# A change to a kernel

A Trainium2 kernel in Tile. Each change is traced through the code before it is run; then its result is given, and at the end why.

## The inputs

From the reference program:

~~~python
D_MODEL = 1024
BATCH = 1
SEQ = 512
DEPTH = 1
N_MEM = 256
MEM_HEADS = 4
MEM_HEAD_DIM = 128
MEM_WIDTH = MEM_HEADS * MEM_HEAD_DIM
D_RNN = 3 * D_MODEL // 4
LRU_BLOCK = 64
N_LRU_BLOCKS = D_RNN // LRU_BLOCK
CONV_WIDTH = 4
LRU_C = 8.0
DIL_GROUPS = ((128, 1), (512, 4), (2048, 16))
N_DIL_GROUPS = len(DIL_GROUPS)
HEADS_PER_GROUP = 4
DIL_HEAD_DIM = 64
N_DIL_HEADS = N_DIL_GROUPS * HEADS_PER_GROUP
DIL_QKV_WIDTH = 3 * N_DIL_HEADS * DIL_HEAD_DIM
DIL_OUT_WIDTH = HEADS_PER_GROUP * DIL_HEAD_DIM
NUM_BUCKETS = 32
MAX_DISTANCE = 2048
N_BRANCHES = 3
D_FF = 4 * D_MODEL
EPS = 1e-6
NEG = -1e30
SPLITS = (D_RNN, 2 * D_RNN, 2 * D_RNN + DIL_QKV_WIDTH, 2 * D_RNN + DIL_QKV_WIDTH + MEM_WIDTH)
D_IN = 2 * D_RNN + DIL_QKV_WIDTH + MEM_WIDTH + N_BRANCHES * D_MODEL
kernel_name = "hybrid_rglru_dilated_attn_memxattn_block"
_drawn_inputs = setup_inputs
def setup_inputs(seed: int = 0) -> dict:
    key = jax.random.key(seed)
    ks = jax.random.split(key, 24)
    f32 = jnp.float32
    def nrm(k, shape, fan_in):
        return jax.random.normal(k, shape, f32) * (fan_in ** -0.5)
    def gain(k, n):
        return 1.0 + 0.05 * jax.random.normal(k, (n,), f32)
    u = jax.random.uniform(ks[11], (D_RNN,), f32, 0.9, 0.999)
    sig = u ** (1.0 / LRU_C)
    lam = jnp.log(sig) - jnp.log1p(-sig)
    return {
        "x": jax.random.normal(ks[0], (BATCH, SEQ, D_MODEL), f32),
        "mem": jax.random.normal(ks[1], (BATCH, N_MEM, D_MODEL), f32),
        "g_mix": gain(ks[2], D_MODEL),
        "w_in": nrm(ks[3], (D_MODEL, D_IN), D_MODEL),
        "b_gate": 0.01 * jax.random.normal(ks[4], (N_BRANCHES * D_MODEL,), f32),
        "conv_w": nrm(ks[5], (CONV_WIDTH, D_RNN), CONV_WIDTH),
        "conv_b": 0.01 * jax.random.normal(ks[6], (D_RNN,), f32),
        "w_rg_a": nrm(ks[7], (N_LRU_BLOCKS, LRU_BLOCK, LRU_BLOCK), LRU_BLOCK),
        "b_rg_a": 0.01 * jax.random.normal(ks[8], (D_RNN,), f32),
        "w_rg_x": nrm(ks[9], (N_LRU_BLOCKS, LRU_BLOCK, LRU_BLOCK), LRU_BLOCK),
        "b_rg_x": 0.01 * jax.random.normal(ks[10], (D_RNN,), f32),
        "lru_lambda": lam,
        "w_lru_out": nrm(ks[12], (D_RNN, D_MODEL), D_RNN),
        "rel_bias": 0.1 * jax.random.normal(ks[13], (NUM_BUCKETS, N_DIL_HEADS), f32),
        "w_dil_out": nrm(ks[14], (DIL_OUT_WIDTH, D_MODEL), DIL_OUT_WIDTH),
        "g_mem": gain(ks[15], D_MODEL),
        "w_mem_kv": nrm(ks[16], (D_MODEL, 2 * MEM_WIDTH), D_MODEL),
        "w_mem_out": nrm(ks[17], (MEM_WIDTH, D_MODEL), MEM_WIDTH),
        "w_out": nrm(ks[18], (D_MODEL, D_MODEL), D_MODEL),
        "g_mlp": gain(ks[19], D_MODEL),
        "w_mlp_in": nrm(ks[20], (D_MODEL, D_FF), D_MODEL),
        "w_mlp_out": nrm(ks[21], (D_FF, D_MODEL), D_FF),
        "g_final": gain(ks[22], D_MODEL),
    }
def setup_inputs(seed=0):
    import zlib
    import numpy as np
    out = dict(_drawn_inputs(seed))
    spreads = {}
    factors = {'g_mix': 2.949,
     'b_gate': 23.781,
     'conv_b': 3.254,
     'b_rg_a': 64.0,
     'b_rg_x': 57.903,
     'rel_bias': 6.605,
     'g_mem': 8.0,
     'g_mlp': 4.768}
    for name, (base, spread) in spreads.items():
        noise = np.random.default_rng([zlib.crc32(name.encode()), seed]).standard_normal(out[name].shape)
        drawn = base * np.exp(spread * noise) if base else spread * noise
        out[name] = __import__('jax').numpy.asarray(drawn.astype(out[name].dtype))
    for name, factor in factors.items():
        out[name] = (out[name] * factor).astype(out[name].dtype)
    return out
~~~

## The kernel

This version passes the check below. Parts that the changes do not touch are left out, as marked.

~~~python
import math
from contextlib import ExitStack
import numpy as np
import concourse.bass as bass
import concourse.tile as tile
from concourse import mybir
from concourse._compat import with_exitstack
from concourse.masks import make_identity
F32 = mybir.dt.float32
F32R = mybir.dt.float32r
AF = mybir.ActivationFunctionType
ALU = mybir.AluOpType
AX = mybir.AxisListType
P = 128
S = 512
D = 1024
KT = D // P
NT = S // P
D_RNN = 768
NC_LRU = D_RNN // P
D_FF = 4096
N_MEM = 256
HPG = 4
HD = 64
EPS = 1e-6
NEG = -1e30
O_LRU = 0
O_GELU = D_RNN
O_Q = 2 * D_RNN
O_K = O_Q + 768
O_V = O_K + 768
O_QM = O_V + 768
O_G = O_QM + 512
NUM_BUCKETS = 32
MAX_DISTANCE = 2048
def _bucket(dist):
    max_exact = NUM_BUCKETS // 2
    df = np.maximum(dist, 1).astype(np.float32)
    large = max_exact + (np.log(df / np.float32(max_exact)) / np.float32(math.log(MAX_DISTANCE / max_exact))
                         * np.float32(NUM_BUCKETS - max_exact)).astype(np.int32)
    large = np.minimum(large, NUM_BUCKETS - 1)
    return np.where(dist < max_exact, dist, large)
# ... lines 43 to 62 left out
def _head_select():
    s = np.zeros((HPG, 2, P), np.float32)
    for hp in range(2):
        for p in range(P):
            s[2 * hp + p // HD, hp, p] = 1.0
    return s
class _Engine:
    def __init__(self, tc, eng):
        self.tc, self.eng, self.pin = tc, eng, False
    def __getattr__(self, name):
        fn = getattr(self.eng, name)
        def call(*a, **k):
            r = fn(*a, **k)
            if self.pin:
                self.tc.keep_in_program_order(r)
            return r
        return call
class _Interleave:
    def __init__(self):
        self.t = 0.0
        self.side = []
    def add(self, gen, delay=0.0):
        self.side.append([self.t + delay, gen])
    def _poll(self):
        again = True
        while again:
            again = False
            for e in list(self.side):
                if e[0] <= self.t:
                    again = True
                    try:
                        e[0] = self.t + next(e[1])
                    except StopIteration:
                        self.side.remove(e)
    def tick(self, us):
        self.t += us
        self._poll()
    def until(self, done):
        while not done():
            self.t = max(self.t, min(e[0] for e in self.side))
            self._poll()
    def drain(self):
        self.until(lambda: not self.side)
@with_exitstack
def hybrid_block(ctx: ExitStack, tc: tile.TileContext, x, mem, g_mix, w_in, b_gate, conv_w, conv_b,
# ... lines 108 to 110 left out
    V, A, G = (_Engine(tc, e) for e in (nc.vector, nc.scalar, nc.gpsimd))
    PE = nc.tensor
    sch = _Interleave()
    cst = ctx.enter_context(tc.tile_pool(name="cst", bufs=1))
    big = ctx.enter_context(tc.tile_pool(name="big", bufs=1))
    sm = ctx.enter_context(tc.tile_pool(name="sm", bufs=1, side="right"))
    sm.tile([P, 40], F32, name="pad")
    wp = ctx.enter_context(tc.tile_pool(name="wp", bufs=1, side="right"))
    mid_ctx = ctx.enter_context(ExitStack())
    mid = mid_ctx.enter_context(tc.tile_pool(name="mid", bufs=1))
    pp = ctx.enter_context(tc.tile_pool(name="pp", bufs=8, space=bass.MemoryType.PSUM))
    dp = ctx.enter_context(tc.tile_pool(name="dp", bufs=1, space=bass.MemoryType.DRAM))
    def psum():
        return pp.tile([P, 512], F32, name="ps", tag="ps")
    def f(t):
        return t.bitcast(F32)
    def split_w(src, n1, n2, lo_eng=None):
        hi = wp.tile([P, n1, n2], F32R, name="whi", tag="whi", bufs=4)
        A.activation(hi, src, AF.Copy)
        lo = wp.tile([P, n1, n2], F32R, name="wlo", tag="wlo", bufs=4)
        (lo_eng or V).tensor_sub(lo, src, f(hi))
        return hi, lo
    def raw_tile(n1, n2):
        return wp.tile([P, n1, n2], F32, name="raw", tag="raw", bufs=2)
    def cols(w, c0, n, k0=0, nk=None):
        nk = (w.shape[0] // P) if nk is None else nk
        return w[k0 * P:(k0 + nk) * P, c0:c0 + n].rearrange("(k p) n -> p k n", p=P)
    def slab(parts):
        raw = raw_tile(KT, 256)
        if parts[0][0] is parts[1][0] and parts[0][1] + P == parts[1][1]:
            nc.sync.dma_start(raw, cols(parts[0][0], parts[0][1], 256))
        else:
            for i, (w, c0) in enumerate(parts):
                nc.sync.dma_start(raw[:, :, i * P:(i + 1) * P], cols(w, c0, P))
        return [split_w(raw[:, :, i * P:(i + 1) * P], KT, P) for i in range(len(parts))]
    def mm3(ps, w, act, nk, k0=0, us=0.648):
        whi, wlo = w
        for k in range(nk):
            ah, al = act(k)
            PE.matmul(ps, whi[:, k0 + k, :], ah, start=k == 0, stop=False)
            PE.matmul(ps, whi[:, k0 + k, :], al, start=False, stop=False)
            PE.matmul(ps, wlo[:, k0 + k, :], ah, start=False, stop=k == nk - 1)
            if k % 2 == 1 and k < nk - 1:
                sch.tick(2 * us)
    ident = cst.tile([P, P], F32, name="ident")
    make_identity(nc, ident)
    nhalf = cst.tile([P, 1], F32, name="nhalf")
    V.memset(nhalf, -0.5)
    hT = (big.tile([P, KT, S], F32R, name="hT_hi", tag="hT_hi"),
          big.tile([P, KT, S], F32R, name="hT_lo", tag="hT_lo"))
    def rstd(xt, sq, tag):
        ss = sm.tile([P, 1], F32, name="ss", tag="ss" + tag, bufs=2)
        A.activation(sq, xt, AF.Square, accum_out=ss)
        return rstd_of(ss, tag)
    def rstd_of(ss, tag):
        ms = sm.tile([P, 1], F32, name="ms", tag="ms" + tag, bufs=2)
        V.tensor_scalar(ms, ss, 1.0 / D, EPS, op0=ALU.mult, op1=ALU.add)
        rs = sm.tile([P, 1], F32, name="rs", tag="rs" + tag, bufs=2)
        G.tensor_tensor(rs, ms, nhalf, op=ALU.pow)
        return rs
    def norm(xt, hn, gb, tag):
        rs = rstd(xt, hn, tag)
        V.scalar_tensor_tensor(hn, xt, rs, gb, op0=ALU.mult, op1=ALU.mult)
    def transp(hn, dst, t):
        for half in range(2):
            ps = psum()
            for k in range(4):
                c = half * 4 + k
                PE.transpose(ps[:, k * P:(k + 1) * P], hn[:, c * P:(c + 1) * P], ident)
            pv = ps.rearrange("p (k n) -> p k n", k=4)
            hv = dst[0][:, half * 4:half * 4 + 4, t * P:(t + 1) * P]
            A.activation(hv, pv, AF.Copy)
            V.tensor_sub(dst[1][:, half * 4:half * 4 + 4, t * P:(t + 1) * P], pv, f(hv))
    def bcast(dst, g):
        nc.sync.dma_start(dst, bass.AP(tensor=g.tensor, offset=g.offset, ap=[[0, P], [1, D]]))
    def half_proj(items, act, evac, mid):
        pss = [psum() for _ in items]
        for half in range(2):
            sl = slice(half * 256, half * 256 + 256)
            for ps, (whi, wlo) in zip(pss, items):
                for k in range(KT):
                    ah, al = act[0][:, k, sl], act[1][:, k, sl]
                    PE.matmul(ps[:, sl], whi[:, k, :], ah, start=k == 0, stop=False)
                    PE.matmul(ps[:, sl], whi[:, k, :], al, start=False, stop=False)
            for ps, (whi, wlo) in zip(pss, items):
                for k in range(KT):
                    PE.matmul(ps[:, sl], wlo[:, k, :], act[0][:, k, sl], start=False, stop=k == KT - 1)
            if half == 0:
                mid()
        for i, ps in enumerate(pss):
            evac(i, ps)
    xr = x.rearrange("o (t p) d -> p (o t) d", p=P)
    vec = cst.tile([P, 72], F32, name="vec")
    vh = cst.tile([P, 72], F32, name="vh")
    hs = cst.tile([HPG, 2, P], F32R, name="hs")
    T0 = mid.tile([P, HPG, 256], F32, name="T0")
    T12 = mid.tile([P, HPG, 2, P], F32, name="T12")
    st_ctx = ctx.enter_context(ExitStack())
    st = st_ctx.enter_context(tc.tile_pool(name="start", bufs=1))
    xs = [st.tile([P, D], F32, name=f"x{t}") for t in range(NT)]
    gb = st.tile([P, D], F32, name="gb")
# ... lines 212 to 222 left out
    V.pin = A.pin = G.pin = True
    hns = [st.tile([P, D], F32, name="hn", bufs=2) for t in range(2)]
    rs = [rstd(xs[t], hns[t], "x") for t in range(2)]
    for t in range(2):
        V.scalar_tensor_tensor(hns[t], xs[t], rs[t], gb, op0=ALU.mult, op1=ALU.mult)
# ... lines 228 to 231 left out
    hns += [st.tile([P, D], F32, name="hn", bufs=2) for t in range(2)]
# ... lines 233 to 235 left out
    V.scalar_tensor_tensor(hns[3], xs[3], rs3, gb, op0=ALU.mult, op1=ALU.mult)
    vrow = st.tile([72, P], F32, name="vrow")
# ... lines 238 to 241 left out
    oh = st.tile([NUM_BUCKETS + 1, 3, 384], F32, name="oh")
    nc.sync.dma_start(oh, onehot)
    rb = st.tile([NUM_BUCKETS + 1, 12], F32, name="rb")
    V.memset(rb, NEG)
    nc.sync.dma_start(rb[0:NUM_BUCKETS], rel_bias)
    hsr = st.tile([HPG, 2, P], F32, name="hsr")
    nc.sync.dma_start(hsr, headsel)
    def hmov(k):
        return hT[0][:, k, :], hT[1][:, k, :]
    ylru = {}
    lpool = {}
    def t512(name, bufs=1, dt=F32):
        return lpool["p"].tile([P, S], dt, name=name, bufs=bufs)
    def lru_x(c, px):
        xl = lpool["p"].tile([P, 640], F32, name="xl", bufs=2)[:, 0:S + 3]
# ... lines 257 to 268 left out
    def lru_gelu(c, pg):
        gl = t512("gl", 3)
        A.activation(gl, pg, AF.Copy)
        u = t512("u")
        A.activation(u, gl, AF.Square)
        V.tensor_scalar(u, u, 0.044715, 1.0, op0=ALU.mult, op1=ALU.add)
        V.tensor_mul(u, u, gl)
        A.activation(u, u, AF.Tanh, scale=math.sqrt(2.0 / math.pi))
        V.scalar_tensor_tensor(gl, u, 1.0, gl, op0=ALU.add, op1=ALU.mult)
        return gl
# ... lines 279 to 287 left out
        A.activation(tt, pr, AF.Tanh, bias=vh[:, 30 + c:31 + c], scale=0.5)
        ti = t512("ti")
        A.activation(ti, pi, AF.Tanh, bias=vh[:, 36 + c:37 + c], scale=0.5)
        V.scalar_tensor_tensor(xc, ti, 1.0, xc, op0=ALU.add, op1=ALU.mult)
        rc = t512("rc", 1)
        A.activation(rc, tt, AF.Exp, bias=nsp[:, c:c + 1], scale=nsp[:, c:c + 1])
        A.activation(tt, tt, AF.Tanh, bias=sp2[:, c:c + 1], scale=sp2[:, c:c + 1])
        return tt, ti, rc
    def lru_scan(c, tt, e_, rc, bx, gl):
        V.tensor_scalar(rc, rc, 0.5, 0.5, op0=ALU.mult, op1=ALU.add)
        V.scalar_tensor_tensor(e_, tt, 1.0, rc, op0=ALU.add, op1=ALU.mult)
        V.scalar_tensor_tensor(rc, e_, 2.0, rc, op0=ALU.subtract, op1=ALU.mult, reverse0=True)
        sq = t512("sq", 1)
        A.activation(sq, tt, AF.Sqrt)
        V.scalar_tensor_tensor(tt, tt, 1.0, rc, op0=ALU.subtract, op1=ALU.mult, reverse0=True)
        V.tensor_mul(sq, sq, rc)
        V.tensor_mul(sq, sq, bx)
        V.tensor_tensor_scan(rc, tt, sq, 0.0, op0=ALU.mult, op1=ALU.add)
        V.scalar_tensor_tensor(gl, gl, 0.5, rc, op0=ALU.mult, op1=ALU.mult)
        y = big.tile([P, 2, S], F32R, name="y", tag="y4", bufs=6)
# ... lines 308 to 311 left out
    def start_rest():
        for t in (2, 3):
            transp(hns[t], hT, t)
    def small_consts():
        ps = psum()
        PE.transpose(ps[:, 0:72], vrow, ident[:72, :72])
        V.tensor_copy(vec, ps[:, 0:72])
        V.tensor_scalar(vh, vec, 0.5, None, op0=ALU.mult)
        bvec = st.tile([HPG, 3, 384], F32, name="bvec")
# ... lines 321 to 326 left out
        bd = dp.tile([HPG, 3, 384], F32, name="bd")
        G.dma_start(bd, bvec)
        bw = dp.tile([P, n_], F32, name="bw")
# ... lines 330 to 333 left out
    first = {}
    half_proj(first_w, hT, lambda i, ps: first.__setitem__(i, ps), start_rest)
    small_consts()
    V.pin = A.pin = G.pin = False
    st_ctx.close()
    sp2 = cst.tile([P, NC_LRU], F32, name="sp2")
    nsp = cst.tile([P, NC_LRU], F32, name="nsp")
    lam = vec[:, 42:48]
    def tiny(name):
        return sm.tile([P, NC_LRU], F32, name=name)
# ... lines 344 to 346 left out
        V.tensor_tensor(ab, ng, lam, op=ALU.max)
        A.activation(ee, ab, AF.Exp, scale=-1.0)
        V.tensor_scalar(zz, ee, 2.0, None, op0=ALU.add)
# ... lines 350 to 357 left out
        V.tensor_scalar(ng, ng, 0.0, 2.0, op0=ALU.max, op1=ALU.mult)
        V.scalar_tensor_tensor(sp2, acc, 4.0, ng, op0=ALU.mult, op1=ALU.add)
        V.tensor_scalar(nsp, sp2, -2.0, None, op0=ALU.mult)
    lru_ctx = ctx.enter_context(ExitStack())
    lpool["p"] = lru_ctx.enter_context(tc.tile_pool(name="lru", bufs=1))
    def lru_side(c, s_, gl):
        yield 14.0
        g_ = lru_gate(c, *s_, rg_hi, rg_lo)
        yield 0.5
        lru_scan(c, *g_, s_[0], gl)
# ... lines 368 to 390 left out
    rg_hi = lpool["p"].tile([P, 2 * NC_LRU, P], F32R, name="rg_hi")
    rg_lo = lpool["p"].tile([P, 2 * NC_LRU, P], F32R, name="rg_lo")
    A.activation(rg_hi, rg_raw, AF.Copy)
    V.tensor_sub(rg_lo, rg_raw, f(rg_hi))
    def q2k(name, dt=F32):
        return mid.tile([P, S], dt, name=name, tag="q", bufs=12)
# ... lines 397 to 412 left out
    def v_proj(g):
        vt = mid.tile([P, 4, 256], F32, name="vt", tag="V", bufs=4)
        raw = raw_tile(KT, 256)
        nc.sync.dma_start(raw, cols(w_in, O_V + g * 256, 256))
        ws = [split_w(raw[:, i * 4:(i + 1) * 4, :], 4, 256) for i in range(2)]
# ... lines 418 to 430 left out
        vd = dp.tile([S, 256], F32, name=f"vd{g}")
        G.dma_start(vd.rearrange("(t p) d -> p t d", p=P), vt)
        vr = mid.tile([P, 4, 256], F32, name="vr", tag="V", bufs=4)
        G.dma_start(vr, vd.rearrange("(i r) d -> i r d", r=4))
        return vr
    def vtile(name):
        return mid.tile([P, D], F32, name=name, tag="V", bufs=4)
# ... lines 438 to 445 left out
        V.scalar_tensor_tensor(mn[t], mn[t], mrs[t], gbmem, op0=ALU.mult, op1=ALU.mult)
    q0 = qk_proj(0, "q")
    lru_in(1)
    k0 = qk_proj(0, "k")
# ... lines 450 to 460 left out
    ap_ = at_ctx.enter_context(tc.tile_pool(name="att", bufs=1))
    def pr_tile(shape, name="pr"):
        return ap_.tile(shape, F32, name=name, tag="pr", bufs=3)
    def pT_tile(shape, name="pT", dt=F32):
        return ap_.tile(shape, dt, name=name, tag="pT", bufs=4)
    mT = (ap_.tile([P, KT, N_MEM], F32R, name="mT_hi", tag="mT_hi"),
          ap_.tile([P, KT, N_MEM], F32R, name="mT_lo", tag="mT_lo"))
    def mem_T():
        for t in range(2):
            transp(mn[t], mT, t)
            sch.t += 0.9
            yield 1.5
    def softmax_stats(sc, mz, i):
        V.tensor_reduce(mz[:, 0, i, :], sc, axis=AX.X, op=ALU.max)
        nm = sm.tile([P, HPG], F32, name="nm", tag="nm", bufs=3)
        V.tensor_scalar(nm, mz[:, 0, i, :], -1.0, None, op0=ALU.mult)
        for h in range(HPG):
            A.activation(sc[:, h, :], sc[:, h, :], AF.Exp, bias=nm[:, h:h + 1],
                         accum_out=mz[:, 1, i, h:h + 1])
    def hrow(tl, h, sl):
        e = h % 2
        return tl[h // 2][e * HD:(e + 1) * HD, sl]
    def p_T(groups):
        res = []
        for i, four in enumerate(groups):
            ps = psum()
            for j, s_ in enumerate(four):
                PE.transpose(ps[:, j * P:(j + 1) * P], s_, ident)
            t_ = pT_tile([P, 4, P])
            pv = ps.rearrange("p (j n) -> p j n", j=4)
            if i % 2:
                V.tensor_copy(t_, pv)
            else:
                A.activation(t_, pv, AF.Copy)
            res.append(t_)
            sch.t += 0.45
        return res
    mzA = sm.tile([P, 2, 4, HPG], F32, name="mzA")
    mzB = sm.tile([P, 2, 4, HPG], F32, name="mzB")
    oAs, oBs = [], []
    def scores_a(b):
        pr = pr_tile([P, HPG, 256])
        j0 = 0 if b else P
        pvs = [psum().rearrange("p (h n) -> p h n", h=2) for _ in range(2)]
        for h in range(HPG):
            PE.matmul(pvs[h % 2][:, h // 2, j0:], hrow(q0, h, slice(b * P, (b + 1) * P)),
                      hrow(k0, h, slice((b - 1) * P + j0, (b + 1) * P)), start=True, stop=True)
        for e in range(2):
            V.tensor_add(pr[:, e::2, j0:], pvs[e][:, :, j0:], T0[:, e::2, j0:])
        softmax_stats(pr[:, :, j0:], mzA, b)
        sch.t += 1.7
        return pr
    def av_out(dst, view, terms):
        ps = psum()
        for h in range(HPG):
            for i, (pt, vv) in enumerate(terms):
                PE.matmul(ps[(h % 2) * HD:(h % 2 + 1) * HD, (h // 2) * P:(h // 2 + 1) * P],
                          vv[:, h * HD:(h + 1) * HD], pt[:, h, :], start=i == 0, stop=i == len(terms) - 1)
        for hp in range(2):
            A.activation(view(dst[hp]), ps[:, hp * P:(hp + 1) * P], AF.Copy)
        sch.t += 1.0 * len(terms)
    def side_a():
        for hp in range(2):
            oAs.append(q2k("oA"))
        pr = scores_a(0)
        yield 2.0
        for b in range(4):
            nxt = scores_a(b + 1) if b < 3 else None
            yield 4.0
            halves = (1,) if b == 0 else (0, 1)
            pts = p_T([[pr[:, h, hf * P:(hf + 1) * P] for h in range(HPG)] for hf in halves])
            yield 3.0
            av_out(oAs, lambda t_: t_[:, b * P:(b + 1) * P],
                   [(pts[i], v0[:, b - 1 + hf, :]) for i, hf in enumerate(halves)])
            pr = nxt
            yield 1.0
    def scores_b(r):
        pr = pr_tile([P, HPG, 2, P])
        sl = slice(r * P, (r + 1) * P)
        pvs = [psum().rearrange("p (h g n) -> p h g n", h=2, g=2) for _ in range(2)]
        for g, (qq, kk) in enumerate(((q1, k1), (q2, k2))):
            for h in range(HPG):
                PE.matmul(pvs[h % 2][:, h // 2, g, :], hrow(qq, h, sl), hrow(kk, h, sl), start=True, stop=True)
        for e in range(2):
            V.tensor_add(pr[:, e::2], pvs[e], T12[:, e::2])
        softmax_stats(pr.rearrange("p h g n -> p h (g n)"), mzB, r)
        sch.t += 1.7
        return pr
    def stats_T(mz, permute):
        st_ = pr_tile([HPG, 2, S], "stT")
        for w in range(2):
            ps = psum()
            for i in range(4):
                PE.transpose(ps[0:HPG, i * P:(i + 1) * P], mz[:, w, i, :], ident)
            if permute:
                V.tensor_copy(st_[:, w].rearrange("p (i r) -> p r i", r=4),
                              ps[0:HPG].rearrange("p (r i) -> p r i", r=4))
            else:
                V.tensor_copy(st_[:, w], ps[0:HPG])
        sch.t += 0.9
        return st_
    odil = {}
    def side_b():
        for hp in range(2):
            oBs.append(q2k("oB"))
        pr = scores_b(0)
        yield 2.0
        for r in range(4):
            nxt = scores_b(r + 1) if r < 3 else None
            yield 4.0
            pts = p_T([[pr[:, h, g, :] for h in range(HPG)] for g in range(2)])
            yield 3.0
            av_out(oBs, lambda t_: t_.rearrange("p (i r) -> p r i", r=4)[:, r, :],
                   [(pts[0], v1[:, r, :]), (pts[1], v2[:, r, :])])
            pr = nxt
            yield 1.0
        sA = stats_T(mzA, False)
        sB = stats_T(mzB, True)
        M = pT_tile([HPG, S], "M")
        V.tensor_tensor(M, sA[:, 0], sB[:, 0], op=ALU.max)
        for s_ in (sA, sB):
            V.tensor_sub(s_[:, 0], s_[:, 0], M)
            A.activation(s_[:, 0], s_[:, 0], AF.Exp)
            V.tensor_mul(s_[:, 1], s_[:, 1], s_[:, 0])
        V.tensor_add(M, sA[:, 1], sB[:, 1])
        V.reciprocal(M, M)
        cf = []
        for s_ in (sA, sB):
            V.tensor_mul(s_[:, 0], s_[:, 0], M)
            ch, cl = pT_tile([HPG, S], "cfh", F32R), pT_tile([HPG, S], "cfl", F32R)
            A.activation(ch, s_[:, 0], AF.Copy)
            V.tensor_sub(cl, s_[:, 0], f(ch))
            cf.append((ch, cl))
        yield 15.0
        for hp in range(2):
            for (ch, cl), o_ in zip(cf, (oAs[hp], oBs[hp])):
                ps = psum()
                PE.matmul(ps, hs[:, hp, :], ch, start=True, stop=False)
                PE.matmul(ps, hs[:, hp, :], cl, start=False, stop=True)
# ... lines 600 to 607 left out
    def side_all():
        yield from mem_T()
        yield from side_a()
        while "b" not in have:
            yield 1.0
        yield from side_b()
        while "m" not in have:
            yield 1.0
        yield from side_mem()
    sch.add(side_all(), 6.0)
    k2 = qk_proj(2, "k")
    v1 = v_proj(1)
    v2 = v_proj(2)
    have.add("b")
    km = []
    for s_ in range(2):
        for w in slab([(w_mem_kv, s_ * 256), (w_mem_kv, s_ * 256 + P)]):
            ps = psum()
            mm3(ps[:, 0:N_MEM], w, lambda k: (mT[0][:, k, :], mT[1][:, k, :]), KT, us=0.324)
            t_ = ap_.tile([P, 2, N_MEM], F32R, name="km", bufs=4)
            A.activation(t_[:, 0], ps[:, 0:N_MEM], AF.Copy)
            V.tensor_sub(t_[:, 1], ps[:, 0:N_MEM], f(t_[:, 0]))
            km.append(t_)
            sch.tick(0.65)
    vps = [psum(), psum()]
    for kh in range(2):
        raw = raw_tile(4, 512)
        nc.sync.dma_start(raw, cols(w_mem_kv, 512, 512, kh * 4, 4))
        for kk in range(2):
            hi, lo = split_w(raw[:, kk * 2:kk * 2 + 2, :], 2, 512)
            for j in range(2):
                k = kh * 4 + kk * 2 + j
                for mc in range(2):
                    ah, al = (mT[i][:, k, mc * P:(mc + 1) * P] for i in range(2))
                    PE.matmul(vps[mc], ah, hi[:, j, :], start=k == 0, stop=False)
                    PE.matmul(vps[mc], ah, lo[:, j, :], start=False, stop=False)
                    PE.matmul(vps[mc], al, hi[:, j, :], start=False, stop=k == KT - 1)
                sch.tick(1.3)
    vm = []
    for mc in range(2):
        t_ = ap_.tile([P, 2, 512], F32R, name="vm", bufs=2)
        A.activation(t_[:, 0], vps[mc], AF.Copy)
        V.tensor_sub(t_[:, 1], vps[mc], f(t_[:, 0]))
        vm.append(t_)
    qmh = ap_.tile([P, 4, S], F32R, name="qmh", tag="mT_hi")
    qml = ap_.tile([P, 4, S], F32R, name="qml", tag="mT_lo")
    for s_ in range(2):
        for e, w in enumerate(slab([(w_in, O_QM + s_ * 256), (w_in, O_QM + s_ * 256 + P)])):
            ps = psum()
            mm3(ps, w, hmov, KT)
            A.activation(qmh[:, 2 * s_ + e], ps, AF.Copy)
            V.tensor_sub(qml[:, 2 * s_ + e], ps, f(qmh[:, 2 * s_ + e]))
            sch.tick(1.3)
    omem = {}
    mscale = 1.0 / math.sqrt(128.0)
    def mem_scores(h):
        pr = pr_tile([P, NT, N_MEM], "prm")
        mx = sm.tile([P, NT], F32, name="mx", bufs=2)
        zz = sm.tile([P, NT], F32, name="zm", bufs=2)
        for th in range(2):
            ps = psum().rearrange("p (t n) -> p t n", t=2)
            for i in range(2):
                t = 2 * th + i
                sl = slice(t * P, (t + 1) * P)
                PE.matmul(ps[:, i, :], qmh[:, h, sl], km[h][:, 0], start=True, stop=False)
                PE.matmul(ps[:, i, :], qmh[:, h, sl], km[h][:, 1], start=False, stop=False)
                PE.matmul(ps[:, i, :], qml[:, h, sl], km[h][:, 0], start=False, stop=True)
            m_ = mx[:, 2 * th:2 * th + 2]
            V.tensor_reduce(m_, ps, axis=AX.X, op=ALU.max)
            V.tensor_scalar(m_, m_, -mscale, None, op0=ALU.mult)
            for i in range(2):
                t = 2 * th + i
                A.activation(pr[:, t, :], ps[:, i, :], AF.Exp, bias=mx[:, t:t + 1], scale=mscale,
                             accum_out=zz[:, t:t + 1])
        V.reciprocal(zz, zz)
        for t in range(NT):
            V.tensor_scalar(pr[:, t, :], pr[:, t, :], zz[:, t:t + 1], None, op0=ALU.mult)
        sch.t += 1.8
        return pr
    def side_mem():
        pr = mem_scores(0)
        yield 2.0
        for h in range(4):
            nxt = mem_scores(h + 1) if h < 3 else None
            yield 4.0
            pts = []
            for mc in range(2):
                ps = psum()
                for t in range(NT):
                    PE.transpose(ps[:, t * P:(t + 1) * P], pr[:, t, mc * P:(mc + 1) * P], ident)
                th, tl = pT_tile([P, S], "pTh", F32R), pT_tile([P, S], "pTl", F32R)
                A.activation(th, ps, AF.Copy)
                V.tensor_sub(tl, ps, f(th))
                pts.append((th, tl))
                sch.t += 0.45
            yield 3.5
            ps = psum()
            for mc in range(2):
                hsl = slice(h * P, (h + 1) * P)
                PE.matmul(ps, vm[mc][:, 0, hsl], pts[mc][0], start=mc == 0, stop=False)
                PE.matmul(ps, vm[mc][:, 0, hsl], pts[mc][1], start=False, stop=False)
# ... lines 709 to 713 left out
            omem[h] = (oh_, ol_)
            pr = nxt
            yield 1.0
    have.add("m")
    branches = (ylru, odil, omem)
    merged = {}
    def pair_m():
        return mid.tile([P, 2, S], F32, name="m", tag="V", bufs=4)
    def pair_gate(c2, b):
        tg = mid.tile([P, 2, S], F32, name="tg", tag="V", bufs=4)
        for e, w in enumerate(slab([(w_in, O_G + b * D + c2 * 256), (w_in, O_G + b * D + c2 * 256 + P)])):
            c = 2 * c2 + e
            ps = psum()
            mm3(ps, w, hmov, KT)
            A.activation(tg[:, e], ps, AF.Tanh, bias=vh[:, 48 + 8 * b + c:49 + 8 * b + c], scale=0.5)
            sch.tick(1.3)
        return tg
    def pair_y(c2, b, w, k0, n, tg, m):
        if b == 1:
            sch.until(lambda: len(odil) == 2)
        for e in range(2):
            ps = psum()
            mm3(ps, w[e], lambda k: branches[b][k], n, k0=k0)
            if b == 0:
                V.scalar_tensor_tensor(m[:, e], tg[:, e], 1.0, ps, op0=ALU.add, op1=ALU.mult)
            else:
                V.scalar_tensor_tensor(tg[:, e], tg[:, e], 1.0, ps, op0=ALU.add, op1=ALU.mult)
                V.tensor_add(m[:, e], m[:, e], tg[:, e])
            sch.tick(1.3)
    def w_branch(c2):
        raw = raw_tile(KT, 256)
        nc.sync.dma_start(raw[:, 0:6], cols(w_lru_out, c2 * 256, 256))
        nc.sync.dma_start(raw[:, 6:8], cols(w_dil_out, c2 * 256, 256))
        return [split_w(raw[:, :, e * P:(e + 1) * P], KT, P) for e in range(2)]
    def w_mem(c2):
        raw = raw_tile(4, 256)
        nc.sync.dma_start(raw, cols(w_mem_out, c2 * 256, 256))
        return [split_w(raw[:, :, e * P:(e + 1) * P], 4, P) for e in range(2)]
    def pair_lru_dil(c2):
        m = pair_m()
        tg0 = pair_gate(c2, 0)
        tg1 = pair_gate(c2, 1)
        w = w_branch(c2)
        pair_y(c2, 0, w, 0, 6, tg0, m)
        pair_y(c2, 1, w, 6, 2, tg1, m)
        return m
    def pair_mem(c2, m, act_tile):
        tg = pair_gate(c2, 2)
        pair_y(c2, 2, w_mem(c2), 0, 4, tg, m)
        for e in range(2):
            t_ = act_tile("mrg")
            A.activation(t_[:, 0], m[:, e], AF.Copy, scale=0.5)
            V.scalar_tensor_tensor(t_[:, 1], m[:, e], 0.5, f(t_[:, 0]), op0=ALU.mult, op1=ALU.subtract)
            merged[2 * c2 + e] = (t_[:, 0], t_[:, 1])
# ... lines 768 to 771 left out
    ep = ctx.enter_context(tc.tile_pool(name="ep", bufs=1, side="right"))
    mg_ctx = ctx.enter_context(ExitStack())
    mg = mg_ctx.enter_context(tc.tile_pool(name="mg", bufs=1, side="right"))
    def act_tile(name):
        return mg.tile([P, 2, S], F32R, name=name, bufs=8)
    pair_mem(0, m0, act_tile)
    pair_mem(1, m1, act_tile)
    for c2 in (2, 3):
        pair_mem(c2, pair_lru_dil(c2), act_tile)
    x2 = {}
    gbm = ep.tile([P, D], F32, name="gbmlp", tag="gain")
    bcast(gbm, g_mlp)
    hmT = []
    def out_w(w, nh, k0):
        ws = []
        for kh in range(2):
            raw = raw_tile(4, 512)
            nc.sync.dma_start(raw, cols(w, nh * 512, 512, k0 + kh * 4, 4))
            ws += [split_w(raw[:, kk * 2:kk * 2 + 2, :], 2, 512) for kk in range(2)]
        return ws
    def out_step(ps, ws, act, t, k, c0=0, c1=512):
        hi, lo = (w[:, :, c0:c1] for w in ws[k // 2])
        ah, al = act[k]
        sl = slice(t * P, (t + 1) * P)
        PE.matmul(ps, ah[:, sl], hi[:, k % 2, :], start=k == 0, stop=False)
        PE.matmul(ps, ah[:, sl], lo[:, k % 2, :], start=False, stop=False)
        PE.matmul(ps, al[:, sl], hi[:, k % 2, :], start=False, stop=k == KT - 1)
    def x2_add(t, nh, ps):
        v = x2[t][:, nh * 512:(nh + 1) * 512]
        V.tensor_add(v, v, ps)
    for t in range(NT):
        x2[t] = big.tile([P, D], F32, name="x2", tag="y4", bufs=6)
        nc.sync.dma_start(x2[t], xr[:, t])
    ws = out_w(w_out, 0, 0)
    acc = [psum() for _ in range(NT)]
    for k in range(KT):
        for t in range(NT):
            out_step(acc[t], ws, merged, t, k)
    for t in range(NT):
        x2_add(t, 0, acc[t])
    ws = out_w(w_out, 1, 0)
    hn = {}
    for t in range(NT):
        ps = psum()
        for k in range(KT):
            out_step(ps, ws, merged, t, k)
        x2_add(t, 1, ps)
        hn[t] = ep.tile([P, D], F32, name="hnx", bufs=2)
        norm(x2[t], hn[t], gbm, "h")
        if t == 0:
            hmT = (big.tile([P, KT, S], F32R, name="hmT_hi", tag="hT_hi"),
                   big.tile([P, KT, S], F32R, name="hmT_lo", tag="hT_lo"))
        else:
            transp(hn[t - 1], hmT, t - 1)
    mid_ctx.close()
    mg_ctx.close()
    ml = ctx.enter_context(tc.tile_pool(name="ml", bufs=1, reuse_waits="tile"))
    def hmmov(k):
        return hmT[0][:, k, :], hmT[1][:, k, :]
    outr = out.rearrange("o (t p) d -> p (o t) d", p=P)
    gbf = ep.tile([P, D], F32, name="gbf", tag="gain")
    bcast(gbf, g_final)
    class Product7:
        def __init__(self, w, k0):
            self.w, self.k0, self.b, self.n = w, k0, {}, 0
        def load(self, kh, nh):
            b = self.b[kh, nh] = ml.tile([P, 4, 512], F32, name="wq", tag=f"wq{kh}{nh}")
            nc.sync.dma_start(b, cols(self.w, nh * 512, 512, self.k0 + kh * 4, 4))
        def stationary(self, src):
            i, self.n = self.n, self.n + 1
            def tl(name):
                if i % 3 == 2:
                    return big.tile([P, 4, 256], F32R, name=name, tag="y4", bufs=6)
                return ml.tile([P, 4, 256], F32R, name=name, tag="s", bufs=4)
            hi, lo = tl("shi"), tl("slo")
            A.activation(hi, src, AF.Copy)
            V.tensor_sub(lo, src, f(hi))
            return hi, lo
        def moving(self, src):
            return [split_w(src[:, 2 * i:2 * i + 2, :], 2, 512) for i in range(2)]
        def sums(self):
            return ml.tile([P, 4, 256], F32, name="u", bufs=2)
        def prep(self, p, sq):
            b11 = self.b[0, 0]
            a11, a21 = (sq[0][:, :, h * 256:(h + 1) * 256] for h in range(2))
            if p == 1:
                return self.stationary(a11), self.moving(b11)
            b12, b21, b22 = (self.b[k] for k in ((0, 1), (1, 0), (1, 1)))
            a12, a22 = (sq[1][:, :, h * 256:(h + 1) * 256] for h in range(2))
            if p == 5:
                self.u = self.sums()
                V.tensor_sub(self.u, a21, a22)
                V.tensor_add(b11, b11, b12)
                return self.stationary(self.u), self.moving(b11)
            if p == 6:
                u, self.u = self.u, self.sums()
                V.tensor_sub(self.u, u, a11)
                V.tensor_add(b11, b11, b22)
                return self.stationary(self.u), self.moving(b11)
            if p == 7:
                V.tensor_sub(a11, a11, a21)
                V.tensor_add(b12, b12, b22)
                return self.stationary(a11), self.moving(b12)
            if p == 4:
                V.tensor_add(b11, b11, b21)
                return self.stationary(a22), self.moving(b11)
            if p == 3:
                V.tensor_add(self.u, self.u, a12)
                return self.stationary(self.u), self.moving(b22)
            return self.stationary(a12), self.moving(b21)
        STEPS = ((1, "x", True, (0, 0), 1), (5, "z", True, (1, 1), 1), (6, "x", False, (0, 1), -1),
                 (7, "x", False, (1, 1), -1), (4, "x", False, (1, 0), 1), (3, "z", False, (0, 1), 1),
                 (2, "y", True, (0, 0), 1))
        def run(self, first, sq, done, free):
            ps = {}
            cur = first
            for n, (p, bank, opens, (th, nh), sign) in enumerate(self.STEPS):
                nxt = self.prep(self.STEPS[n + 1][0], sq) if n < 6 else None
                if n < 6:
                    free(self.STEPS[n + 1][0])
                (ah, al), ws = cur
                for e in range(2):
                    t = 2 * th + e
                    if opens:
                        ps[bank, e] = psum()
                    for c0, c1 in ((0, 512),) if n < 6 or e == 0 or done is None else ((0, 256), (256, 512)):
                        o = ps[bank, e][:, c0:c1]
                        for k in range(4):
                            hi, lo = (w[:, k % 2, c0:c1] for w in ws[k // 2])
                            sl = slice(e * P, (e + 1) * P)
                            more = {"skip_group_check": not opens}
                            PE.matmul(o, ah[:, k, sl], hi, start=opens and k == 0, stop=False, **more)
                            PE.matmul(o, ah[:, k, sl], lo, start=False, stop=False, **more)
                            PE.matmul(o, al[:, k, sl], hi, start=False, stop=k == 3, **more)
                        v = x2[t][:, nh * 512 + c0:nh * 512 + c1]
                        (V.tensor_add if sign > 0 else V.tensor_sub)(v, v, o)
                        if done is not None and p in (2, 3, 7, 4):
                            done(t, nh, c0, c1)
                cur = nxt
                yield
    ss0 = {}
    def final(t, nh, c0, c1):
        v = x2[t][:, nh * 512 + c0:nh * 512 + c1]
        if t not in ss0:
            ss0[t] = sm.tile([P, 1], F32, name=f"ss0_{t}")
            jk = ep.tile([P, 512], F32, name="jk", tag="hnx", bufs=2)
            A.activation(jk, v, AF.Square, accum_out=ss0[t])
            V.tensor_scalar(ss0[t], ss0[t], 1.0 / D, EPS, op0=ALU.mult, op1=ALU.add)
            G.tensor_tensor(v, v, gbf[:, nh * 512:(nh + 1) * 512], op=ALU.mult)
            return
        if c0 == 0:
            outs[t] = ep.tile([P, D], F32, name="hnx", bufs=2)
        o_ = outs[t]
        s1 = sm.tile([P, 1], F32, name="s1", bufs=4)
        A.activation(o_[:, nh * 512 + c0:nh * 512 + c1], v, AF.Square, accum_out=s1)
        V.scalar_tensor_tensor(ss0[t], s1, 1.0 / D, ss0[t], op0=ALU.mult, op1=ALU.add)
        if c1 < 512:
            return
        rs = sm.tile([P, 1], F32, name="rsf", bufs=2)
        G.tensor_tensor(rs, ss0[t], nhalf, op=ALU.pow)
        f0, l0 = (1 - nh) * 512, nh * 512
        A.activation(o_[:, f0:f0 + 512], x2[t][:, f0:f0 + 512], AF.Copy, scale=rs)
        nc.sync.dma_start(outr[:, t, f0:f0 + 512], o_[:, f0:f0 + 512])
        V.scalar_tensor_tensor(o_[:, l0:l0 + 512], x2[t][:, l0:l0 + 512], rs, gbf[:, l0:l0 + 512],
                               op0=ALU.mult, op1=ALU.mult)
        nc.sync.dma_start(outr[:, t, l0:l0 + 512], o_[:, l0:l0 + 512])
    outs = {}
    sqs = [[] for _ in range(4)]
    prods = [Product7(w_mlp_out, q * 8) for q in range(4)]
    firsts = {}
    FREE = {7: (0, 1), 4: (0, 0), 3: (1, 1), 2: (1, 0)}
    def mlp_in(q):
        sq = sqs[q]
        def mlp_evac(n, ps):
            if n % 4 == 0:
                sq.append(ml.tile([P, 4, S], F32, name="sq", bufs=4))
            v = sq[n // 4][:, n % 4, :]
            A.activation(v, ps, AF.Relu)
            V.tensor_mul(v, v, v)
        for s_ in range(4):
            c0 = q * 1024 + s_ * 256
            ws = slab([(w_mlp_in, c0), (w_mlp_in, c0 + P)])
            if q == 0 and s_ == 0:
                half_proj(ws, hmT, mlp_evac, lambda: transp(hn[3], hmT, 3))
                yield
                yield
                continue
            for e, w in enumerate(ws):
                ps = psum()
                mm3(ps, w, hmmov, KT)
                mlp_evac(2 * s_ + e, ps)
                if (s_, e) == (2, 1):
                    firsts[q] = prods[q].prep(1, sq)
                yield
    for n, _ in enumerate(mlp_in(0)):
        if n in (1, 3, 4, 5):
            prods[0].load(*((0, 0), (0, 1), (1, 1), (1, 0))[(1, 3, 4, 5).index(n)])
    for q in range(4):
        ins = mlp_in(q + 1) if q < 3 else iter(())
        def free(p):
            if q < 3 and p in FREE:
                prods[q + 1].load(*FREE[p])
        for _ in prods[q].run(firsts[q], sqs[q], final if q == 3 else None, free):
            next(ins, None)
        next(ins, None)
_INS = ["x", "mem", "g_mix", "w_in", "b_gate", "conv_w", "conv_b", "w_rg_a", "b_rg_a", "w_rg_x", "b_rg_x",
        "lru_lambda", "w_lru_out", "rel_bias", "w_dil_out", "g_mem", "w_mem_kv", "w_mem_out", "w_out",
        "g_mlp", "w_mlp_in", "w_mlp_out", "g_final"]
_OUTS = [((1, 512, 1024), "float32")]
def kernel(**inputs):
    import concourse.bacc as _bacc
    from concourse.bass_utils import run_bass_kernel_spmd as _run
    nc = _bacc.Bacc("TRN2", target_bir_lowering=False, num_devices=1)
    arrays, args = {}, []
    consts = {"onehot": _bucket_onehots(), "headsel": _head_select()}
    for name in _INS + list(consts):
        a = np.ascontiguousarray(consts[name] if name in consts else inputs[name])
        arrays[f"in_{name}_dram"] = a
        args.append(nc.dram_tensor(f"in_{name}_dram", a.shape, mybir.dt.from_np(a.dtype), kind="ExternalInput").ap())
    for i, (shape, dtype) in enumerate(_OUTS):
        dt = mybir.dt.from_np(np.dtype(dtype))
        args.append(nc.dram_tensor(f"out_{i}_dram", shape, dt, kind="ExternalOutput").ap())
    with tile.TileContext(nc) as tc:
        hybrid_block(tc, *args)
    r = _run(nc, [arrays], core_ids=[0])
    return r.results[0]["out_0_dram"]
~~~

## The check

Each version is built for the chip and then run in the instruction-level simulator with its race detector on. The run must end, and the outputs must be finite and agree with the reference within bounds. A version can fail by a data race, a semaphore race, a deadlock, NaN or inf, wrong values, a read of memory that it has not written, or a refusal by the build. The simulator fills memory that was never written with NaN and refuses most reads of bytes that still belong to an earlier tile. Tile gives a tile its slot at its first write; tiles of one tag take their slots in the order in which the code first writes them, while other ready work may be reordered; a deadlock over slots is found when the kernel is built. The race detector takes semaphore waits and drains, with what follows from them, as order. Queue order serves between TensorE's matmuls and transposes, except in the row-tile case below; on another engine it does not order a compute instruction's write after an earlier compute instruction's read, whatever the distance. It also counts as data races, when nothing orders them, two engines on one PSUM bank and 32-partition quadrant, reads included; two matmuls from different row tiles of one tiling mode into one bank and quadrant; and two Pool instructions in which different Q7 cores both read or both write the same 16 partitions, the cores being counted from each operand's start partition. A wait on an engine's compute instruction covers its earlier compute instructions. Most reads of SBUF or PSUM bytes last written under another tensor's name are refused, padding included.

## Change 1, to the kernel above

~~~diff
--- before.py
+++ after.py
@@ -833,7 +833,7 @@
     bcast(gbf, g_final)
     class Product7:
         def __init__(self, w, k0):
-            self.w, self.k0, self.b, self.n = w, k0, {}, 0
+            self.w, self.k0, self.b, self.ps, self.n = w, k0, {}, {}, 0
         def load(self, kh, nh):
             b = self.b[kh, nh] = ml.tile([P, 4, 512], F32, name="wq", tag=f"wq{kh}{nh}")
             nc.sync.dma_start(b, cols(self.w, nh * 512, 512, self.k0 + kh * 4, 4))
@@ -847,68 +847,87 @@
             A.activation(hi, src, AF.Copy)
             V.tensor_sub(lo, src, f(hi))
             return hi, lo
-        def moving(self, src):
-            return [split_w(src[:, 2 * i:2 * i + 2, :], 2, 512) for i in range(2)]
         def sums(self):
             return ml.tile([P, 4, 256], F32, name="u", bufs=2)
         def prep(self, p, sq):
             b11 = self.b[0, 0]
             a11, a21 = (sq[0][:, :, h * 256:(h + 1) * 256] for h in range(2))
             if p == 1:
-                return self.stationary(a11), self.moving(b11)
+                self.stat = self.stationary(a11)
+                return b11
             b12, b21, b22 = (self.b[k] for k in ((0, 1), (1, 0), (1, 1)))
             a12, a22 = (sq[1][:, :, h * 256:(h + 1) * 256] for h in range(2))
             if p == 5:
                 self.u = self.sums()
                 V.tensor_sub(self.u, a21, a22)
                 V.tensor_add(b11, b11, b12)
-                return self.stationary(self.u), self.moving(b11)
-            if p == 6:
+                act, w = self.u, b11
+            elif p == 6:
                 u, self.u = self.u, self.sums()
                 V.tensor_sub(self.u, u, a11)
                 V.tensor_add(b11, b11, b22)
-                return self.stationary(self.u), self.moving(b11)
-            if p == 7:
+                act, w = self.u, b11
+            elif p == 7:
                 V.tensor_sub(a11, a11, a21)
                 V.tensor_add(b12, b12, b22)
-                return self.stationary(a11), self.moving(b12)
-            if p == 4:
+                act, w = a11, b12
+            elif p == 4:
                 V.tensor_add(b11, b11, b21)
-                return self.stationary(a22), self.moving(b11)
-            if p == 3:
+                act, w = a22, b11
+            elif p == 3:
                 V.tensor_add(self.u, self.u, a12)
-                return self.stationary(self.u), self.moving(b22)
-            return self.stationary(a12), self.moving(b21)
+                act, w = self.u, b22
+            else:
+                act, w = a12, b21
+            self.stat = self.stationary(act)
+            return w
         STEPS = ((1, "x", True, (0, 0), 1), (5, "z", True, (1, 1), 1), (6, "x", False, (0, 1), -1),
                  (7, "x", False, (1, 1), -1), (4, "x", False, (1, 0), 1), (3, "z", False, (0, 1), 1),
                  (2, "y", True, (0, 0), 1))
-        def run(self, first, sq, done, free):
-            ps = {}
-            cur = first
-            for n, (p, bank, opens, (th, nh), sign) in enumerate(self.STEPS):
-                nxt = self.prep(self.STEPS[n + 1][0], sq) if n < 6 else None
-                if n < 6:
-                    free(self.STEPS[n + 1][0])
-                (ah, al), ws = cur
+        def parts(self, n, sq, done, free):
+            p, bank, opens, (th, nh), sign = self.STEPS[n]
+            last = n == 6 and done is not None
+            now = {}
+            def split(kh):
+                if kh == 0:
+                    now["w"] = self.prep(p, sq)
+                    now["a"] = self.stat
+                now[kh] = split_w(now["w"][:, 2 * kh:2 * kh + 2, :], 2, 512)
+                if kh == 1:
+                    free(p)
+            def mult(e, kh, c0, c1):
+                (ah, al), (whi, wlo) = now["a"], now[kh]
+                o = self.ps[bank, e][:, c0:c1]
+                sl = slice(e * P, (e + 1) * P)
+                for kk in range(2):
+                    k = 2 * kh + kk
+                    hi, lo = whi[:, kk, c0:c1], wlo[:, kk, c0:c1]
+                    more = {"skip_group_check": not opens}
+                    PE.matmul(o, ah[:, k, sl], hi, start=opens and k == 0, stop=False, **more)
+                    PE.matmul(o, ah[:, k, sl], lo, start=False, stop=False, **more)
+                    PE.matmul(o, al[:, k, sl], hi, start=False, stop=k == 3, **more)
+            def add(e, c0=0, c1=512):
+                t = 2 * th + e
+                v = x2[t][:, nh * 512 + c0:nh * 512 + c1]
+                (V.tensor_add if sign > 0 else V.tensor_sub)(v, v, self.ps[bank, e][:, c0:c1])
+                if done is not None and p in (2, 3, 7, 4):
+                    done(t, nh, c0, c1)
+            def multiply(kh):
+                if kh == 0 and opens:
+                    for e in range(2):
+                        self.ps[bank, e] = psum()
+                if last:
+                    if kh == 1:
+                        for e, c0, c1 in ((0, 0, 512), (1, 0, 256), (1, 256, 512)):
+                            mult(e, 0, c0, c1)
+                            mult(e, 1, c0, c1)
+                            add(e, c0, c1)
+                    return
                 for e in range(2):
-                    t = 2 * th + e
-                    if opens:
-                        ps[bank, e] = psum()
-                    for c0, c1 in ((0, 512),) if n < 6 or e == 0 or done is None else ((0, 256), (256, 512)):
-                        o = ps[bank, e][:, c0:c1]
-                        for k in range(4):
-                            hi, lo = (w[:, k % 2, c0:c1] for w in ws[k // 2])
-                            sl = slice(e * P, (e + 1) * P)
-                            more = {"skip_group_check": not opens}
-                            PE.matmul(o, ah[:, k, sl], hi, start=opens and k == 0, stop=False, **more)
-                            PE.matmul(o, ah[:, k, sl], lo, start=False, stop=False, **more)
-                            PE.matmul(o, al[:, k, sl], hi, start=False, stop=k == 3, **more)
-                        v = x2[t][:, nh * 512 + c0:nh * 512 + c1]
-                        (V.tensor_add if sign > 0 else V.tensor_sub)(v, v, o)
-                        if done is not None and p in (2, 3, 7, 4):
-                            done(t, nh, c0, c1)
-                cur = nxt
-                yield
+                    mult(e, kh, 0, 512)
+                    if kh == 1:
+                        add(e)
+            return [(lambda kh=kh: split(kh), lambda kh=kh: multiply(kh)) for kh in range(2)]
     ss0 = {}
     def final(t, nh, c0, c1):
         v = x2[t][:, nh * 512 + c0:nh * 512 + c1]
@@ -938,42 +957,59 @@
     outs = {}
     sqs = [[] for _ in range(4)]
     prods = [Product7(w_mlp_out, q * 8) for q in range(4)]
-    firsts = {}
-    FREE = {7: (0, 1), 4: (0, 0), 3: (1, 1), 2: (1, 0)}
-    def mlp_in(q):
-        sq = sqs[q]
-        def mlp_evac(n, ps):
-            if n % 4 == 0:
-                sq.append(ml.tile([P, 4, S], F32, name="sq", bufs=4))
-            v = sq[n // 4][:, n % 4, :]
-            A.activation(v, ps, AF.Relu)
-            V.tensor_mul(v, v, v)
-        for s_ in range(4):
-            c0 = q * 1024 + s_ * 256
-            ws = slab([(w_mlp_in, c0), (w_mlp_in, c0 + P)])
-            if q == 0 and s_ == 0:
-                half_proj(ws, hmT, mlp_evac, lambda: transp(hn[3], hmT, 3))
-                yield
-                yield
-                continue
-            for e, w in enumerate(ws):
-                ps = psum()
-                mm3(ps, w, hmmov, KT)
-                mlp_evac(2 * s_ + e, ps)
-                if (s_, e) == (2, 1):
-                    firsts[q] = prods[q].prep(1, sq)
-                yield
-    for n, _ in enumerate(mlp_in(0)):
-        if n in (1, 3, 4, 5):
-            prods[0].load(*((0, 0), (0, 1), (1, 1), (1, 0))[(1, 3, 4, 5).index(n)])
+    raws = {}
+    def load_in(m):
+        if m < 16:
+            raws[m] = raw_tile(KT, 256)
+            nc.sync.dma_start(raws[m], cols(w_mlp_in, m * 256, 256))
+    def hidden(q, n, ps):
+        if n % 4 == 0:
+            sqs[q].append(ml.tile([P, 4, S], F32, name="sq", bufs=4))
+        v = sqs[q][n // 4][:, n % 4, :]
+        A.activation(v, ps, AF.Relu)
+        V.tensor_mul(v, v, v)
+    def in_part(q, n):
+        now = {}
+        def split():
+            m, e = q * 4 + n // 2, n % 2
+            now["w"] = split_w(raws[m][:, :, e * P:(e + 1) * P], KT, P)
+            if e == 1:
+                load_in(m + 2)
+        def multiply():
+            ps = psum()
+            mm3(ps, now["w"], hmmov, KT)
+            hidden(q, n, ps)
+            if q == 0 and n in (2, 3, 4, 5):
+                prods[0].load(*LOADS[n - 2])
+        return now, split, multiply
+    LOADS = ((0, 0), (0, 1), (1, 1), (1, 0))
+    FREE = dict(zip((4, 7, 3, 2), LOADS))
+    parts = [in_part(0, n)[1:] for n in range(2, 8)]
     for q in range(4):
-        ins = mlp_in(q + 1) if q < 3 else iter(())
-        def free(p):
+        def free(p, q=q):
             if q < 3 and p in FREE:
                 prods[q + 1].load(*FREE[p])
-        for _ in prods[q].run(firsts[q], sqs[q], final if q == 3 else None, free):
-            next(ins, None)
-        next(ins, None)
+        tiles = (2, 2, 1, 1, 1, 1, 0) if q == 2 else (1, 1, 1, 1, 1, 1, 2) if q < 2 else (0,) * 7
+        slot = iter(range(8))
+        for n in range(7):
+            parts += prods[q].parts(n, sqs[q], final if q == 3 else None, free)
+            for _ in range(tiles[n]):
+                parts.append(in_part(q + 1, next(slot))[1:])
+    load_in(0)
+    load_in(1)
+    lead = [in_part(0, n) for n in range(2)]
+    for now, split, _ in lead:
+        split()
+    for split, _ in parts[:2]:
+        split()
+    half_proj([now["w"] for now, _, _ in lead], hmT, lambda n, ps: hidden(0, n, ps),
+              lambda: transp(hn[3], hmT, 3))
+    for split, _ in parts[2:4]:
+        split()
+    for i, (_, multiply) in enumerate(parts):
+        multiply()
+        if i + 4 < len(parts):
+            parts[i + 4][0]()
 _INS = ["x", "mem", "g_mix", "w_in", "b_gate", "conv_w", "conv_b", "w_rg_a", "b_rg_a", "w_rg_x", "b_rg_x",
         "lru_lambda", "w_lru_out", "rel_bias", "w_dil_out", "g_mem", "w_mem_kv", "w_mem_out", "w_out",
         "g_mlp", "w_mlp_in", "w_mlp_out", "g_final"]
~~~

### Trace

1. The diff, hunk by hunk.
- `Product7.__init__`: adds `self.ps` (dict). `moving` is removed.
- `prep`: same arithmetic on `b11`, `b12`, `self.u`, `a11`. It stores `self.stat` (tags "s", "y4") and returns the weight tile unsplit.
- `run` becomes `parts`: two parts per product (kh = 0, 1), each with one `split_w` (tags whi, wlo) and one `multiply` on banks x, z, y.
- The `mlp_in` generator becomes `load_in` (tag raw), `hidden` (tag sq) and `in_part`. `firsts` goes. FREE is rebuilt by zip.
- The driver builds a list of parts. Splits run four parts ahead of multiplies.

2. Is the FREE map the same? `dict(zip((4, 7, 3, 2), LOADS))` gives 4:(0,0), 7:(0,1), 3:(1,1), 2:(1,0), equal to the old one. `free(p)` now follows the kh = 1 split. Last readers: b12 in p7, b11 in p4, b22 in p3, b21 in p2. Each reload of a single-slot wq tag is written after both halves were split. `free(p, q=q)` binds q, so late calls load the right product.

3. Part layout. Indices 0..5 are in_part(0, 2..7). For q = 0, 1, offsets are n0: 0,1 with in at 2; n1: 3,4,5; up to n5: 15,16,17; n6: 18,19 with in at 20,21; 22 parts. For q = 2, n0: 0,1 with in 2,3; n1: 4,5 with in 6,7; n2: 8,9,10; n3: 11,12,13; n4: 14,15,16; n5: 17,18,19; n6: 20,21. Input counts are 6+2 = 8 and 2+2+4 = 8, matching `iter(range(8))`.

4. Does any `prep` read a weight not yet loaded? q = 0: prep(1) is index 6, split after multiply 2. Multiply 0 loaded (0,0), and prep(1) returns before b12 is looked up. prep(5) is index 9, split after multiply 5, and (0,1), (1,1), (1,0) came at multiplies 1, 2, 3. All present. For q+1, b11 is loaded at p4 of q and the last tile at p2, both before their splits.

5. Does `prep` read a hidden tile that is unfinished? An early read would be one of memory not yet written under that tile's name, which the check refuses. q = 0: prep(1) needs sq[0], hidden 0..3, written by `half_proj` and multiplies 0, 1; it runs after multiply 2. prep(5) needs a22 from sq[1], hidden 4..7; multiply 5 is hidden 7, and split 9 is emitted just after it. q = 1, 2: prep(1) at offset 22 follows multiply 18, hidden 0..3 sit at 2, 5, 8, 11; prep(5) at 25 follows multiply 21, which is hidden 7, again with nothing to spare. q = 3: prep(5) is offset 24, split after multiply 20, with hidden 7 at 19. Complete on each boundary.

6. In-place updates under lookahead. prep(5) rewrites b11 by `V.tensor_add(b11, b11, b12)`. Product 1's kh = 1 split of `now["w"][:, 2:4]` is an earlier part, and splits are emitted in list order, so it reads the old b11. Likewise p7 rewrites a11 after p6 subtracted it, and p3 rewrites u after p6's stationary copy. `now["a"] = self.stat` is taken at once, so a later prep does not replace it. Dependencies recorded in this order keep the old values.

7. Tag whi/wlo, four slots. Lead takes two, parts 0 and 1 two; `half_proj` consumes the lead's; parts 2, 3 reuse them. In the loop split i+4 follows multiply i, so parts i+1..i+3 plus the new one make four. The final product defers kh = 0 to the kh = 1 multiply, holding two slots, but these are the last two parts and no split follows. Shapes [P,8,128] and [P,2,512] are both 4 KiB.

8. Tag "s", four slots, two pairs; y4 has six slots with x2 holding four, one pair left. Per product the pattern is s,s,y,s,s,y,s and then s,s again. Can three "s" pairs be live? At q = 2 to 3 there is no input part between: n6 at 20,21, n0 at 22,23, n1 at 24. Split 24 is emitted after multiply 20, but its hi needs the slot of n6's hi, which multiply 21 still reads. So a first write precedes, in code, the release it needs.

9. Is that a cycle? Multiply 21's matmuls need n6's stationary, whi/wlo of part 21 (split after multiply 17) and bank y, opened at 20. None depends on split 24. PE is not held by the waiting ScalarE copy, and the next whi allocation (part 24) needs only multiply 20. The VectorE add of multiply 21 is not needed for the "s" release. So split 24 waits for PE and proceeds: a stall, not a deadlock. With inputs between (q = 0, 1) split 25 follows multiply 21 and n6 ended at 19. Inside q = 3, n6 reuses n3's pair, finished before n4's multiply. y4: n2 and n5 are three products apart.

10. Other slots. raw, two: `load_in(m + 2)` comes after the e = 1 split of m, the last reader of that slot; m goes 0..15, guarded by `m < 16`. Part 2 is hidden 4, m = 2, loaded by lead's e = 1 split. sq, four: q+1's first pair is written while q-1's is past its last split. u, two: the next q's p5 takes p5's old one, whose readers are done.

11. PSUM. Long-lived banks are x two, z two, y two, plus one transient for `mm3`: at most seven at a time in steady state. In q = 2 more input tiles fall inside x's life (x,x,in,in,z,z,in,in, then n2's in). Would a ninth tile block on x's slot? Slots come from a free pool and earlier `mm3` slots are released by `hidden`, so no wait on x arises.

12. Accumulation flags. `start=opens and k == 0` fires with k = 2*kh+kk = 0 only in kh = 0; kh = 1 continues with start False; stop is k == 3. e = 0 and e = 1 hold separate banks, so neither start clears the other's bits (the Trainium skill's PSUM page scopes the clear to one bank by the written quadrants). In the last product, e = 1 columns 256:512 start again in the bank of columns 0:256; only bits are cleared, data stays, and that half is complete. VectorE's read of the first half beside PE's writes is serialized by bank tracking. All matmuls of `mult` and of the input parts are full-row, one row tile.

13. Final sums. STEPS and signs are unchanged; `add` passes the same t, nh, c0, c1, and `done` fires for p7, p4, p3, p2. At p2, t = 1 is already in `ss0` from p3, and `outs[1]` is made at c0 = 0 before columns 256:512. The same path as before holds.

14. Lead phase. `half_proj` gets two (whi, wlo) pairs, and its `mid` transposes hn[3] before the second half. `hidden(0, 0)` appends sq[0]. Part 0 multiplies after full hmT. Tuple shapes agree: `[1:]` gives (split, multiply), as `parts` does. Pool sizes do not grow.

15. Weighing. No fault was found. The riskiest access is the "s" slot at split 24 of q = 2 to 3, closed by multiply 21 depending only on splits already emitted; next is a22 at prep(5), closed by hidden 7 being the multiply just before. What remains is a residual chance of a slot deadlock at build. The forecast is a pass.

Verdict before the run: it passes the check (chance of passing: 85 in 100).

### Result

The version passed the check. It also gave the right result on a Trainium2 chip.

## Why change 1 passed

A near version read memory that it had not written, or went out of bounds:

~~~text
RuntimeError: Attempt to read data for sbuf tensor sq_6181 (id: 736) accessed memory that's potentially conflicting with
  - sq_5087 (line 967, id: 597)
~~~

From that version to this one:

~~~diff
--- before.py
+++ after.py
@@ -990,9 +990,10 @@
             if q < 3 and p in FREE:
                 prods[q + 1].load(*FREE[p])
-        for n in range(8):
-            if n < 7:
-                parts += prods[q].parts(n, sqs[q], final if q == 3 else None, free)
-            if q < 3:
-                parts.append(in_part(q + 1, n)[1:])
+        tiles = (2, 2, 1, 1, 1, 1, 0) if q == 2 else (1, 1, 1, 1, 1, 1, 2) if q < 2 else (0,) * 7
+        slot = iter(range(8))
+        for n in range(7):
+            parts += prods[q].parts(n, sqs[q], final if q == 3 else None, free)
+            for _ in range(tiles[n]):
+                parts.append(in_part(q + 1, next(slot))[1:])
     load_in(0)
     load_in(1)
~~~

The tightest place is the four-part lookahead: `parts[i + 4][0]()` writes a split just after multiply i, so `prep(5)` must come after the hidden multiply that fills `a22`. For the products of q = 0 and 1, that multiply is the one immediately before; for q = 2, whose own `tiles` begins with 2, `prep(5)` is offset 26, written after multiply 22, and hidden 7 is multiply 21.

During q = 2 the next product (q = 3) has no input parts between its own. Its `prep(5)` is offset 24, so it is written after multiply 20. `tiles = (2, 2, 1, 1, 1, 1, 0) if q == 2` puts the eight inputs at offsets 2, 3, 6, 7, 10, 13, 16 and 19. Hidden 7 is therefore done one multiply earlier than that split needs.

The near version's `for n in range(8)` gives the same order as this one for q = 0 and 1, but at q = 2 it leaves hidden 7 at offset 21. `V.tensor_sub(self.u, a21, a22)` is then written before the last quarter of that `sq` tile. Its message fits: `sq_6181` is read where the bytes still belong to `sq_5087`. The message names the tiles and line 967, not the reading instruction, but by the part order this subtraction is the only read of an `sq` tile written before its data. The rule comes from the message and the stated check: most reads must follow, in code, the write under that tile's name.

The trace in hindsight. Step 5 decided it: it placed hidden 7 at 19 ahead of the split after multiply 20 for q = 3, and step 3's layout recounts correctly. One phrase in step 15 is too wide: "closed by hidden 7 being the multiply just before". That is true for q = 0 and 1; for q = 3 hidden 7 is multiply 19 and multiply 20 lies between. Step 5 is also wrong for q = 2: two input parts follow its first product, so `prep(5)` is offset 26, after multiply 22, with one multiply to spare, and step 9's "split 25" is likewise 26 on the way from q = 1 to q = 2. Both errors leave the verdict unchanged. Step 15 also ranked the "s" slot above `a22`, while the near run broke on the `sq` tile. The pass settles the doubt of steps 8 and 9: the build found no cycle over the "s" slots. Step 11's "Slots come from a free pool" concerns the allocator and is not shown by the kernel's lines. No verdict step needed a left-out line.

To carry over. When splits or preparations are issued a fixed number of parts ahead of multiplies, number the parts for each outer trip, the last trip without interleaved producers above all, and check that each tile's last producing multiply is written before the preparation that reads it.
